# A change to a kernel

A Trainium2 kernel in raw Bass. Each change is traced through the code before it is run; then its result is given, and at the end why.

## The inputs

From the reference program:

~~~python
D_MODEL = 1024
BATCH = 1
SEQ = 256
DEPTH = 2
MEM_LEN = 256
DA_HEADS = 8
DA_HEAD_DIM = 64
DA_V_DIM = 2 * DA_HEAD_DIM
DA_WIDTH = DA_HEADS * DA_V_DIM
QK_WIDTH = DA_HEADS * 2 * DA_HEAD_DIM
LAMBDA_INIT_SCALE = 0.1
CONV_WIDTH = 512
CONV_K = 3
MEM_HEADS = 4
MEM_HEAD_DIM = 128
MEM_WIDTH = MEM_HEADS * MEM_HEAD_DIM
N_BRANCH = 3
ROPE_THETA = 10000.0
Q_BLOCK = 128
N_EXPERTS = 16
N_GROUPS = 4
EXPERTS_PER_GROUP = N_EXPERTS // N_GROUPS
TOP_K = 2
D_FF_EXPERT = 512
EXPERT_BLOCK = 128
LN_EPS = 1e-5
RMS_EPS = 1e-5
DEEPNORM_ALPHA = (2 * DEPTH) ** 0.25
DEEPNORM_BETA = (8 * DEPTH) ** -0.25
IN_SIZES = (QK_WIDTH, QK_WIDTH, DA_WIDTH, CONV_WIDTH, CONV_WIDTH, CONV_WIDTH, MEM_WIDTH, N_BRANCH * D_MODEL)
IN_COLS = sum(IN_SIZES)
IN_SPLITS = tuple(sum(IN_SIZES[:i + 1]) for i in range(len(IN_SIZES) - 1))
CTX_LEN = 256
GRID_W = 64
HEAD_DIM = 64
A_Q_HEADS = 6
A_KV_HEADS = 2
F_GROUPS = 4
F_GROUP_CH = 64
C_Q_HEADS = 6
C_KV_HEADS = 2
WINDOW = 128
NORM_EPS = 1e-6
def setup_inputs(seed=0):
    out = dict(first_inputs(seed))
    for name, value in second_inputs(seed + 1).items():
        if name != "x":
            out[name + "_2"] = value
    return out
def setup_inputs(seed=0):
    import zlib
    import numpy as np
    out = dict(_drawn_inputs(seed))
    spreads = {}
    factors = {'mem': 3.428,
     'lambda_q1': 8.0,
     'lambda_k1': 2.909,
     'lambda_q2': 6.58,
     'lambda_k2': 6.841,
     'diff_subln_g': 8.0,
     'w_mem_kv': 3.347,
     'w_br_mem': 3.481,
     'router_bias': 8.0,
     'b_ada_2': 3.621,
     'g_mix_2': 4.895,
     'q_norm_2': 8.0,
     'k_norm_2': 8.0,
     'sink_2': 8.0}
    for name, (base, spread) in spreads.items():
        noise = np.random.default_rng([zlib.crc32(name.encode()), seed]).standard_normal(out[name].shape)
        drawn = base * np.exp(spread * noise) if base else spread * noise
        out[name] = __import__('jax').numpy.asarray(drawn.astype(out[name].dtype))
    for name, factor in factors.items():
        out[name] = (out[name] * factor).astype(out[name].dtype)
    return out
~~~

## The kernel

This version passes the check below. Parts that the changes do not touch are left out, as marked.

~~~python
from contextlib import ExitStack, contextmanager
import math
import concourse.bass as bass
from concourse import mybir
ALU = mybir.AluOpType
ACT = mybir.ActivationFunctionType
F32 = mybir.dt.float32
I32 = mybir.dt.int32
AX_X = mybir.AxisListType.X
P = 128
D = 1024
DC = D // P
T = 256
TC = T // P
DEPTH = 2
# ... lines 16 to 19 left out
TAPS = 3
EXPERTS = 16
PER_GROUP = 4
# ... lines 23 to 28 stand in the diff
TILE = 4096
HALF = T * D // P // 2
NEG = -1e30
# ... lines 32 to 36 left out
NORM_EPS = 1e-6
# ... lines 38 to 52 left out
class Counts:
    def __init__(self, engine):
        self.engine, self.k, self.loops = engine, {}, []
    def value(self, name):
        v = self.k.get(name, 0)
        for var, steps in self.loops:
            if steps.get(name, 0):
                v = var * steps[name] + v
        return v
    def next(self, name, n=1):
        self.k[name] = self.k.get(name, 0) + n
        return self.value(name)
# ... lines 65 to 68 left out
        before = dict(self.k)
# ... lines 70 to 79 left out
def build(nc, a, out):
    ctx = ExitStack()
    with ctx:
        def sb(name, shape, dt=F32):
            return ctx.enter_context(nc.sbuf_tensor(name, shape, dt))
        def sem(name):
            return ctx.enter_context(nc.semaphore(name))
# ... lines 87 to 90 left out
        s_loaded = [sem(f"slot{i}_loaded") for i in range(RING)]
        s_free = sem("slots_free")
        s_full = {"act": sem("psum_full_for_act"), "dve": sem("psum_full_for_dve")}
# ... lines 94 to 110 left out
        s_square = sem("squares_ready")
        s_var = sem("variance_ready")
        s_sqrt = sem("root_ready")
        s_scaled = sem("normalised_ready")
        s_norm = sem("norm_out_ready")
# ... lines 116 to 121 left out
        s_sig = sem("sigmoid_ready")
# ... lines 123 to 126 left out
        s_tables2 = sem("second_tables_loaded")
        s_final = sem("out_tile_ready")
        s_out = sem("out_written")
# ... lines 130 to 135 stand in the diff
        AR = sb("arena", [P, 18432])
        ident = sb("ident", [P, P])
        ones = sb("ones", [P, P])
        mean_d = sb("mean_d", [P, P])
        mean_v = sb("mean_v", [P, P])
        mean_h = sb("mean_h", [P, P])
        before = sb("before", [P, P])
# ... lines 143 to 149 left out
        ada = sb("ada", [P, DEPTH, 48, 2])
# ... lines 151 to 157 left out
        picks = sb("picks", [P, 2])
        neglam = sb("neglam", [P, DEPTH])
        subg = sb("subg", [P, DEPTH])
        qk_norm = sb("qk_norm", [P, 2, DEPTH])
# ... lines 162 to 167 stand in the diff
                n *= s
            v = AR[:, start:start + n]
            if len(shape) == 2:
                v = v.rearrange("p (a b) -> p a b", a=shape[0])
            elif len(shape) == 3:
                v = v.rearrange("p (a b c) -> p a b c", a=shape[0], b=shape[1])
            return v
# ... lines 175 to 211 left out
        h2 = view(0, DC, 2 * T)
# ... lines 213 to 217 left out
        root2 = view(13824, 2 * T)
        squares_h = view(12288, 4, 2 * T)
        four = view(16384, 2, 2 * T)
        tmp3, tmp4 = view(17408, T), view(17664, T)
        sq2 = view(4096, DC, 2 * T)
# ... lines 223 to 228 stand in the diff
        banks = ctx.enter_context(nc.psum_tensor("banks", [P, 8, 512], F32))
        bank = [banks[:, i, :] for i in range(8)]
        block = ctx.enter_context(nc.Block())
        def lncol(which, l, c, n=1):
            return vecA[:, ds(16 * which + 8 * l + c, n)]
# ... lines 234 to 236 left out
        def _(sp):
            C = Counts("sp")
            for n in ("x", "mem", "ctx_2"):
                sp.dma_start(raw[n], a[n].rearrange("(c p) d -> p c d", p=P)).then_inc(s_inputs, 16)
# ... lines 241 to 253 stand in the diff
                tile(block_of("w_br_conv", l))
                for c in (0, 1):
                    tile(block_of("w_mem_kv", l * 2 + c))
# ... lines 257 to 271 left out
                if l == DEPTH - 1:
                    sp.dma_start(dftL, a["dft_tokens"]).then_inc(s_tables2, 16)
                    sp.dma_start(memT[:, 4:7, :], a["dft_channels_rope"]).then_inc(s_tables2, 16)
                sp.wait_ge(s_rounds, C.next("rounds"))
# ... lines 276 to 282 stand in the diff
                            base = (l * (T // SLOTS - 1) + rd - 1) * PAIRS + pr
                            for i, name in enumerate(("w_exp_gate", "w_exp_up", "w_exp_down")):
                                for e in range(2):
                                    src = block_of(name, l * EXPERTS + pr * 2 + e)
                                    dst = ring[:, 2 * i + e, :]
                                    sp.dma_start(dst, src).then_inc(o_loaded, 16)
                            sp.wait_ge(o_loaded, base * 96 + 96)
                            settle(sp)
                            sp.wait_ge(o_used, base + 1)
# ... lines 292 to 308 stand in the diff
            sp.wait_ge(s_out, 16 * TC)
        @block.gpsimd
        def _(pool):
# ... lines 312 to 365 left out
        def _(pe):
            C = Counts("pe")
            last = {}
            at = [0]
            turn = {"act": 0, "dve": 0}
            unsent = [0]
            def mm(out, weights, moving, start, stop, more=False):
                ins = nc.tensor.matmul(out, weights, moving, start=start, stop=stop)
                if unsent[0] and (more or not stop):
                    ins.then_inc(s_free, unsent[0])
                    unsent[0] = 0
                return ins
            def release():
                if unsent[0]:
                    pe.drain().then_inc(s_free, unsent[0])
                    unsent[0] = 0
            def free(b):
                if b in last:
                    pe.wait_ge(*last.pop(b))
            def full(ins, b, who):
                ins.then_inc(s_full[who], 1)
                last[b] = (s_read[who], C.next("read_" + who))
            def wait_read(who):
                pe.wait_ge(s_read[who], C.value("read_" + who))
            def all_read():
# ... lines 391 to 394 left out
                last.clear()
            def ring_bank(who):
                b = (0 if who == "act" else 2) + turn[who] % 2
# ... lines 398 to 405 stand in the diff
            def used(n=1):
                unsent[0] += n
            def slot(s, k, n):
                return ring[:, s, 0:k * n].rearrange("p (k n) -> p k n", k=k)
            def feature_product(w, chunk, src, nt, who, kc=DC, normed=False):
                b = ring_bank(who)
                for k in range(kc):
                    if normed:
                        pe.wait_ge(s_norm, C.next("norm"))
                    ins = mm(bank[b][:, 0:nt], w[:, k, chunk * P:chunk * P + P], src[:, k, 0:nt],
                             start=(k == 0), stop=(k == kc - 1))
                full(ins, b, who)
# ... lines 418 to 437 left out
            def norm_sums(chunks, nt, mat, b, each=None):
                free(b)
                for c, ch in enumerate(chunks):
                    if each:
                        pe.wait_ge(each, C.next("square"))
# ... lines 443 to 450 left out
            def square_step(squares, c, nt, b):
                pe.wait_ge(s_square, C.next("square"))
                sum_step(squares[:, c, 0:nt], c, nt, b)
# ... lines 454 to 606 left out
            for l in range(DEPTH):
# ... lines 608 to 641 left out
                exped, copied, summed = {}, {}, None
                for s in range(len(UNITS1) + 3):
# ... lines 644 to 661 left out
                    if summed:
                        fold(summed)
                        summed = None
# ... lines 665 to 683 left out
                    if s in ADA_STEPS:
                        partial_sums()
                        summed = last[0]
# ... lines 687 to 727 left out
                for k in range(DC):
                    pe.wait_ge(s_norm, C.next("norm"))
# ... lines 730 to 750 left out
                more = pe.value_load(rounds_i[0:1, 0:1])
# ... lines 752 to 758 left out
                with pe.Else():
                    pe.drain().then_inc(o_used, PAIRS * N_OVER)
                    pe.sem_inc(s_full["act"], OVER_INC["full_act"] * N_OVER)
                    pe.sem_inc(s_full["dve"], OVER_INC["full_dve"] * N_OVER)
# ... lines 763 to 766 left out
            pe.wait_ge(s_norm, C.next("norm", DC))
            all_read()
# ... lines 769 to 774 stand in the diff
                def turned_values(kind):
# ... lines 776 to 782 stand in the diff
                        evicted[n] = last[(turn["act"] - 1) % 2]
                        if n == 4:
# ... lines 785 to 801 left out
                def tokens(i):
# ... lines 803 to 815 left out
                for s in range(len(units) + 3):
                    if s < len(units):
                        kind, hp, qb, k0, n = units[s]
# ... lines 819 to 849 left out
                    if 0 <= s - 3 < len(units):
                        kind, hp, qb, k0, n = units[s - 3]
                        b = HEADS_OUT[s % 2]
                        pe.wait_ge(*copied.pop(s - 3))
                        free(b)
                        for k in range(n):
                            for par in range(2):
                                kv = (2 * hp + par) // 3
                                ins = mm(bank[b][64 * par:64 * par + 64, 0:P],
                                         vt2[:, kind, k0 + k, 64 * kv:64 * kv + 64],
                                         probT2[(s - 3) % 2][:, par, k * P:k * P + P], start=(k == 0), stop=(k == n - 1))
# ... lines 861 to 867 stand in the diff
                            for i, k in enumerate((0, 1, 2, 3, 4, 5, 6, 7)):
                                if i == 0:
# ... lines 870 to 873 left out
                                    pe.wait_ge(*out_of[1])
                                ins = mm(bank[b][:, 0:nt], w[:, k, 0:P], h2[:, k, 0:nt], start=(i == 0), stop=(i == 7))
# ... lines 876 to 917 stand in the diff
                transposes([h2[:, c0 + j, tc * P:tc * P + P] for j in range(4)], ring_bank("act"), "act")
            all_read()
        @block.scalar
        def _(act):
            C = Counts("act")
            turn = [0]
            fn = nc.scalar.activation
            rows = [(stackA, 16 * i, 16, a[n].rearrange("l (c p) -> (l c) p", p=P)) for i, n in
# ... lines 926 to 932 left out
            for st, r0, n, src in rows:
                act.dma_start(st[r0:r0 + n, :], src).then_inc(s_params, 16)
            for i, n in enumerate(("q_norm_2", "k_norm_2")):
                for half in range(2):
                    act.dma_start(stackC[42 + 2 * i:44 + 2 * i, 64 * half:64 * half + 64], a[n]).then_inc(s_params, 16)
# ... lines 938 to 945 left out
            def take():
                act.wait_ge(s_full["act"], C.next("full_act"))
# ... lines 948 to 950 left out
            def done(ins):
                ins.then_inc(s_read["act"], 1)
            def copy_chunk(dst, n=T, func=ACT.Copy, scale=1.0):
                done(fn(dst, take()[:, 0:n], func, scale=scale))
            def squares(chunks):
                for dst, src in chunks:
                    fn(dst, src, ACT.Square).then_inc(s_square, 1)
            def root(dst):
                act.wait_ge(s_var, C.next("var"))
                fn(dst, dst, ACT.Sqrt).then_inc(s_sqrt, 1)
# ... lines 961 to 963 left out
            def layer_norm(src, which, l):
                table_of(ACT.Sqrt)
                for c in range(0, DC, 2):
                    act.wait_ge(s_centred, C.next("centred"))
                    fn(sq1[:, c:c + 2, :], src[:, c:c + 2, :], ACT.Square).then_inc(s_square, 2)
                root(root1)
                for c in range(DC):
                    act.wait_ge(s_scaled, C.next("scaled"))
# ... lines 972 to 1017 left out
            for l in range(DEPTH):
# ... lines 1019 to 1034 left out
                for s in range(len(UNITS1) + 2):
                    if 0 <= s - 2:
                        what, _, n = UNITS1[s - 2]
# ... lines 1038 to 1040 left out
                    if s < len(UNITS1):
                        n, o = UNITS1[s][2] * P, 8 * (s % 2)
                        act.wait_ge(s_max, C.next("max"))
                        for c in range(2):
                            ins = fn(probs1[s % 2][:, c, 0:n], bank[SCORE_BANKS[s % 2] + c][:, 0:n], ACT.Exp,
                                     bias=tiny[:, o + c:o + c + 1], accum_out=tiny[:, o + 2 + c:o + 3 + c])
                        ins.then_inc(s_exp, 1)
                    if s in ADA_STEPS:
                        act.wait_ge(s_full["act"], C.next("full_act"))
# ... lines 1050 to 1077 left out
                more = act.value_load(rounds_i[0:1, 0:1])
# ... lines 1079 to 1083 left out
                with act.Else():
                    act.drain().then_inc(s_sig, PAIRS * N_OVER)
                    act.sem_inc(s_read["act"], OVER_INC["read_act"] * N_OVER)
                layer_norm(acc, 2, l)
            def squares2(dst, nt, wait):
                for c in range(DC):
                    if wait:
                        act.wait_ge(s_scaled, C.next("scaled"))
                    fn(dst[:, c, 0:nt], X[:, c, 0:nt], ACT.Square).then_inc(s_square, 1)
            def modulate(nt, shift):
                root(root2[:, 0:nt])
                for c in range(DC):
                    act.wait_ge(s_scaled, C.next("scaled"))
                    for j in range(nt // T):
# ... lines 1098 to 1103 stand in the diff
                nt = tokens2(l)
                modulate(2 * T, lambda c, j: ada[:, l, c, j:j + 1])
                def raw_copy(n):
                    copy_chunk(pj[:, n, 0:proj_tokens(l, n)], proj_tokens(l, n), scale=0.125 if n in (5, 6, 7) else 1.0)
# ... lines 1108 to 1112 left out
                for n in range(4):
                    m = proj_tokens(l, n)
                    fn(squares_h[:, n, 0:m], pj[:, n, 0:m], ACT.Square).then_inc(s_square, 1)
# ... lines 1116 to 1127 left out
                for s in range(len(units) + 2):
                    what, i = fourier.get(s, (None, 0))
                    if what == "channels":
                        for g in range(2):
                            b = (0, 1)[g] if i == 0 else SCORE_BANKS[len(units) % 2] + g
                            act.wait_ge(s_full["act"], C.next("full_act"))
                            done(nc.scalar.copy(four[:, g, :], bank[b][:]))
                    if 0 <= s - 2:
                        n = units[s - 2][4] * P
                        act.wait_ge(s_full["act"], C.next("full_act"))
                        done(nc.scalar.copy(probT2[s % 2][:, :, 0:n], banks[:, TURNED:TURNED + 2, 0:n]))
                    if s < len(units):
                        kind, n, o = units[s][0], units[s][4] * P, 8 * (s % 2)
                        act.wait_ge(s_max, C.next("max"))
                        for par in range(2):
                            ins = fn(probs2[s % 2][:, par, 0:n], banks[:, SCORE_BANKS[s % 2] + par, 0:n], ACT.Exp,
                                     bias=tiny[:, o + par:o + par + 1], accum_out=tiny[:, o + 2 + par:o + 3 + par])
                        if kind:
# ... lines 1146 to 1151 stand in the diff
                    if i >= 2:
                        act.wait_ge(s_ff_read, C.next("ff_read"))
                    fn(sig2[:, i % 2, 0:nt], b[:, 0:nt], ACT.Sigmoid).then_inc(s_sig, 1)
# ... lines 1155 to 1162 left out
        def _(dve):
# ... lines 1164 to 1166 left out
            tt, tsc, stt, drain = v.tensor_tensor, v.tensor_scalar, v.scalar_tensor_tensor, v.drain
            def take():
                dve.wait_ge(s_full["dve"], C.next("full_dve"))
# ... lines 1170 to 1172 left out
            def filled():
                dve.wait_ge(s_full["dve"], C.next("full_dve"))
            def done(ins):
                ins.then_inc(s_read["dve"], 1)
# ... lines 1177 to 1181 left out
            def variance(b, dst, eps, w):
                filled()
                done(tsc(dst, bank[b][:, 0:w], eps, None, ALU.add))
                drain().then_inc(s_var, 1)
            def inverse(dst):
                dve.wait_ge(s_sqrt, C.next("sqrt"))
                v.reciprocal(dst, dst)
                drain()
            def layer_norm(src):
# ... lines 1191 to 1200 left out
                for c in range(DC):
                    tt(src[:, c, :], src[:, c, :], root1, ALU.mult).then_inc(s_scaled, 1)
                dve.wait_ge(s_norm, C.next("norm", DC))
# ... lines 1204 to 1293 left out
            for l in range(DEPTH):
# ... lines 1295 to 1393 left out
                wide = lambda ap, n: ap.unsqueeze(2).to_broadcast([P, ap.shape[1], n])
# ... lines 1395 to 1477 left out
                more = dve.value_load(rounds_i[0:1, 0:1])
# ... lines 1479 to 1492 left out
            def rms(nt, which, l, scale0, b=0):
                for c in range(DC):
                    if scale0 is not None:
                        tsc(gmod[:, c, :], ada[:, l, scale0 + c, :], 1.0, lncol(which, l, c), ALU.add, ALU.mult)
                variance(b, root2[:, 0:nt], NORM_EPS, nt)
                inverse(root2[:, 0:nt])
                for c in range(DC):
                    if scale0 is not None:
                        tt(h2[:, c, 0:nt], X[:, c, 0:nt], root2[:, 0:nt], ALU.mult).then_inc(s_scaled, 1)
# ... lines 1502 to 1510 stand in the diff
                for n in range(4):
                    m = proj_tokens(l, n)
                    inverse(squares_h[:, n, 0:m])
                    stt(pj[:, n, 0:m], pj[:, n, 0:m], qk_norm[:, n // 3, l:l + 1], squares_h[:, n, 0:m], ALU.mult, ALU.mult)
# ... lines 1515 to 1531 left out
                for s in range(len(units) + 3):
                    if s < len(units):
                        kind, hp, qb, k0, n = units[s]
# ... lines 1535 to 1565 left out
                    if 0 <= s - 3:
                        kind, hp, qb = units[s - 3][0:3]
                        filled()
                        done(v.tensor_copy(h2[:, (0, 5)[kind] + hp, qb * P:qb * P + P], bank[HEADS_OUT[s % 2]][:, 0:P]))
                def gated_residual(c, b, g0):
                    for j in range(nt // T):
                        ins = stt(X[:, c, j * T:j * T + T], b[:, j * T:j * T + T], ada[:, l, g0 + c, j:j + 1],
# ... lines 1573 to 1581 stand in the diff
                    drain()
                    b = take()
                    done(tt(ff[:, i, 0:nt], ff[:, i, 0:nt], b[:, 0:nt], ALU.mult))
# ... lines 1585 to 1588 left out
def _constants(np):
# ... lines 1590 to 1592 left out
    at = 2 * np.pi * (np.outer(t, t) % T) / T
    norm = 1.0 / math.sqrt(T * 64)
    tokens = np.stack([f[c * P:(c + 1) * P] for f in (np.cos(at), -np.sin(at)) for c in range(TC)], axis=1) * norm
# ... lines 1596 to 1605 left out
    sin = np.concatenate([np.sin(ang), -np.sin(ang)] * 2)[:, None]
    return {"inv_freq": inv_freq, "dft_tokens": tokens.astype(np.float32),
            "dft_channels_rope": np.concatenate([channels, cos, sin], axis=1).astype(np.float32)}
# ... lines 1609 to 1622 stand in the diff
            for k0 in range(0, k // P, rows):
# ... lines 1624 to 1636 stand in the diff
        arrays[f"in_{name}"] = value
        aps[name] = nc.dram_tensor(f"in_{name}", value.shape, mybir.dt.from_np(value.dtype), kind="ExternalInput").ap()
    out = nc.dram_tensor("out_x", (T, D), F32, kind="ExternalOutput").ap()
# ... lines 1640 to 1642 left out
~~~

## The check

Each version is built for the chip and then run in the instruction-level simulator with its race detector on. The run must end, and the outputs must be finite and agree with the reference within bounds. A version can fail by a data race, a semaphore race, a deadlock, NaN or inf, wrong values, a read of memory that it has not written, or a refusal by the build. The simulator fills memory that was never written with NaN and refuses most reads of bytes that still belong to an earlier tile.

## Change 1, to the kernel above

~~~diff
--- before.py
+++ after.py
@@ -23,6 +23,12 @@
 FF1 = 512
 FF2 = 2816
 FC2 = FF2 // P
+FU2 = FC2 // 2
+FK2 = FC2 // 2
+KH = DC // 2
+DOWN_SLOTS = (2, 0, 1, 5)
+SUM_BANK = 7
+LATE_SLOTS = [(2, 0, 1, 3, 4, 5)[i % 6] for i in range(3 + 2 + FU2 + DC)]
 SLOTS = 64
 PAIRS = EXPERTS // 2
 RING = 6
@@ -130,6 +136,12 @@
         s_settled = sem("settled")
         o_loaded = sem("overflow_weights_loaded")
         o_used = sem("overflow_weights_used")
+        s_first = sem("first_product_copied")
+        s_wsum = sem("weight_sums_ready")
+        s_tsum = sem("token_sums_ready")
+        s_x_gate = sem("token_gate_ready")
+        s_ctx_gate = sem("context_gate_ready")
+        s_ff_half = sem("ff_half_written")
         ring = sb("ring", [P, RING, TILE])
         X = sb("X", [P, DC, 2 * T])
         memT = sb("memT", [P, DC, T])
@@ -162,6 +174,7 @@
         gmod = sb("gmod", [P, DC, 2])
         tiny = sb("tiny", [P, 64])
         rounds_i = sb("rounds_i", [1, 1], I32)
+        wsums = sb("wsums", [P, 3 * FK2 * P])
         def view(start, *shape):
             n = 1
             for s in shape:
@@ -223,6 +236,21 @@
         ff = view(4096, FC2, 2 * T)
         sig2 = view(15360, 2, 2 * T)
         out_tok = view(4096, TC, D)
+        ring_flat = ring[:].rearrange("p s n -> p (s n)")
+        def spare(start, *shape):
+            n = 1
+            for k in shape:
+                n *= k
+            v = ring_flat[:, 3 * TILE + start:3 * TILE + start + n]
+            return v.rearrange("p (a b) -> p a b", a=shape[0]) if len(shape) == 2 else v
+        ff_t1, ff_t2, ff_t4 = (spare(FK2 * T * i, FK2, T) for i in range(3))
+        h_t1, h_t2, h_t4 = (spare(3 * FK2 * T + KH * T * i, KH, T) for i in range(3))
+        down_late = 3 * FK2 * T - 2 * TILE
+        sum2, sum3, sum4 = (wsums[:, KH * 2 * P * i:KH * 2 * P * (i + 1)].rearrange("p (k n) -> p k n", k=KH)
+                            for i in range(3))
+        dsum2, dsum3, dsum4 = (wsums[:, FK2 * P * i:FK2 * P * (i + 1)].rearrange("p (k n) -> p k n", k=FK2)
+                               for i in range(3))
+        first_p, u_two, u_three, ctx_gate = (view(16384 + 512 * i, 512) for i in range(4))
         dftL = memT[:, 0:4, :]
         dftC = memT[:, 4, :]
         cos2, sin2 = memT[:, 5, :], memT[:, 6, :]
@@ -241,13 +269,15 @@
             sp.sem_inc(s_free, RING)
             sp.wait_ge(s_params, PARAM_DMAS * 16)
             at = [0]
+            held_by = {s: s - RING for s in range(RING)}
             def block_of(name, row):
                 return a[name][ds(row, 1)].rearrange("a p n -> (a p) n")
-            def tile(src):
-                s = at[0] % RING
+            def tile(src, slot=None, start=0):
+                s = at[0] % RING if slot is None else slot
+                sp.wait_ge(s_free, RING + held_by[s] + 1)
+                held_by[s] = at[0]
                 at[0] += 1
-                sp.wait_ge(s_free, C.next("free"))
-                sp.dma_start(ring[:, s, 0:src.shape[1]], src).then_inc(s_loaded[s], 16)
+                sp.dma_start(ring[:, s, start:start + src.shape[1]], src).then_inc(s_loaded[s], 16)
             for l in range(DEPTH):
                 for c in (0, 1, 2, 3, 4, 5, 6, 7, 8, 12, 13):
                     tile(block_of("w_in", l * 16 + c))
@@ -276,7 +306,7 @@
                 settle(sp)
                 more = sp.value_load(rounds_i[0:1, 0:1])
                 with sp.If(more >= 1):
-                    sp.wait_ge(s_free, C.value("free") + RING)
+                    sp.wait_ge(s_free, at[0] + RING)
                     settle(sp)
                     with sp.Fori(1, T // SLOTS) as rd:
                         with sp.Fori(0, PAIRS) as pr:
@@ -292,17 +322,26 @@
                             settle(sp)
                 with sp.Else():
                     sp.sem_inc(o_loaded, 96 * PAIRS * (T // SLOTS - 1))
-            for l in range(DEPTH):
-                for c in range(3):
-                    tile(a["w_in_2"][3 * l + c])
-                for c in range(2):
-                    tile(a["w_out_2"][2 * l + c])
-                for c in range(6):
-                    n = DC * min(512, FF2 - 512 * c)
-                    tile(a["w_gate_2"][6 * l + c, :, 0:n])
-                    tile(a["w_up_2"][6 * l + c, :, 0:n])
-                for c in range(6):
-                    tile(a["w_down_2"][6 * l + c, :, 0:512 * min(8, FC2 - 8 * (c % 3))])
+            for c in range(3):
+                tile(a["w_in_2"][c], c)
+            for c in range(2):
+                tile(a["w_out_2"][c], 3 + c)
+            for u in range(FU2):
+                tile(a["w_ffn_2"][u], u % 3)
+            held_by[5] = at[0] - 1
+            for i in range(DC):
+                s = DOWN_SLOTS[i % 4]
+                tile(a["w_down_2"][i], s, down_late if s == 5 else 0)
+            held_by[3] = held_by[4] = at[0] - 1
+            late = list(LATE_SLOTS)
+            for c in range(3):
+                tile(a["w_in_2"][3 + c], late.pop(0))
+            for c in range(2):
+                tile(a["w_out_2"][2 + c], late.pop(0))
+            for u in range(FU2):
+                tile(a["w_ffn_2"][FU2 + u], late.pop(0))
+            for i in range(DC):
+                tile(a["w_down_2"][DC + i], late.pop(0))
             for n in range(TC):
                 sp.wait_ge(s_final, n + 1)
                 sp.dma_start(out[P * n:P * n + P, :], view(4096 + D * n, D)).then_inc(s_out, 16)
@@ -398,8 +437,8 @@
                 turn[who] += 1
                 free(b)
                 return b
-            def next_tile():
-                s = at[0] % RING
+            def next_tile(slot=None):
+                s = at[0] % RING if slot is None else slot
                 at[0] += 1
                 pe.wait_ge(s_loaded[s], C.next(f"loaded{s}", 16))
                 return s
@@ -769,6 +808,83 @@
             pe.wait_ge(s_tables2, 32)
             for c in range(DC):
                 square_step(h2, c, 2 * T, 0)
+            def seven_products():
+                hx, hc = h2[:, :, 0:T], h2[:, :, T:2 * T]
+                for u in range(FU2):
+                    w = slot(next_tile(u % 3), DC, 4 * P)
+                    def gate_up(b, weights, tokens, each=None):
+                        free(b)
+                        for c in range(2):
+                            for k in range(KH):
+                                if each and c == 0:
+                                    pe.wait_ge(*each())
+                                ins = mm(bank[b][:, c * T:c * T + T], weights[:, k, c * P:c * P + P], tokens[:, k, :],
+                                         start=(k == 0), stop=(k == KH - 1))
+                        return ins
+                    normed = (lambda: (s_norm, C.next("norm"))) if u == 0 else None
+                    summed = (lambda: (s_tsum, C.next("tsum"))) if u == 0 else None
+                    gate_up(0, w[:, 0:KH, 0:2 * P], hx[:, 0:KH, :], normed).then_inc(s_full["act"], 1)
+                    last[0] = (s_first, C.next("first"))
+                    if u == 0:
+                        full(gate_up(1, w[:, KH:DC, 0:2 * P], hx[:, KH:DC, :], normed), 1, "dve")
+                    pe.wait_ge(s_wsum, C.next("wsum"))
+                    full(gate_up(5, sum2, h_t2, summed), 5, "dve")
+                    if u == 0:
+                        pe.wait_ge(s_tsum, C.next("tsum"))
+                    full(gate_up(6, sum3, hc[:, 0:KH, :]), 6, "dve")
+                    full(gate_up(4, w[:, 0:KH, 2 * P:4 * P], h_t1), 4, "dve")
+                    if u:
+                        full(gate_up(1, w[:, KH:DC, 0:2 * P], hx[:, KH:DC, :]), 1, "dve")
+                    if u == 0:
+                        pe.wait_ge(s_tsum, C.next("tsum"))
+                    full(gate_up(3, w[:, KH:DC, 2 * P:4 * P], h_t4), 3, "dve")
+                    pe.wait_ge(s_wsum, C.next("wsum"))
+                    full(gate_up(2, sum4, hc[:, KH:DC, :]), 2, "dve")
+                    used()
+                C.next("norm", DC)
+                fx, fc = ff[:, :, 0:T], ff[:, :, T:2 * T]
+                for u in range(DC // 2):
+                    s = [next_tile(DOWN_SLOTS[(2 * u + half) % 4]) for half in range(2)]
+                    wa, wb = (ring[:, i, (down_late if i == 5 else 0):(down_late if i == 5 else 0) + FK2 * 2 * P]
+                              .rearrange("p (k n) -> p k n", k=FK2) for i in s)
+                    def down(b, weights, tokens):
+                        free(b)
+                        for k in range(FK2):
+                            ins = mm(bank[b][:, 0:T], weights[:, k, :], tokens[:, k, :],
+                                     start=(k == 0), stop=(k == FK2 - 1))
+                        return ins
+                    if u == 0:
+                        pe.wait_ge(s_ff_half, 2 * FU2 - 1)
+                    down(0, wa[:, :, 0:P], fx[:, 0:FK2, :]).then_inc(s_full["act"], 1)
+                    last[0] = (s_first, C.next("first"))
+                    if u == 0:
+                        full(down(1, wb[:, :, 0:P], fx[:, FK2:FC2, :]), 1, "dve")
+                        pe.wait_ge(s_tsum, C.next("tsum", FU2 - FU2 // 2))
+                    pe.wait_ge(s_wsum, C.next("wsum"))
+                    full(down(5, dsum2, ff_t2), 5, "dve")
+                    full(down(6, dsum3, fc[:, 0:FK2, :]), 6, "dve")
+                    full(down(4, wa[:, :, P:2 * P], ff_t1), 4, "dve")
+                    if u:
+                        full(down(1, wb[:, :, 0:P], fx[:, FK2:FC2, :]), 1, "dve")
+                    full(down(3, wb[:, :, P:2 * P], ff_t4), 3, "dve")
+                    used(2)
+                    pe.wait_ge(s_wsum, C.next("wsum"))
+                    full(down(2, dsum4, fc[:, FK2:FC2, :]), 2, "dve")
+                    if u:
+                        for c in (2 * u - 1, 2 * u - 2):
+                            square_down(c)
+                for c in (DC - 1, DC - 2):
+                    square_down(c)
+            downs = [0]
+            def square_down(c):
+                if downs[0] == 0:
+                    free(SUM_BANK)
+                pe.wait_ge(s_square, C.next("square"))
+                ins = mm(bank[SUM_BANK][:], mean_d[:], h2[:, c, :], start=(downs[0] == 0), stop=(downs[0] == DC - 1))
+                downs[0] += 1
+                if downs[0] == DC:
+                    full(ins, SUM_BANK, "dve")
+            late = list(LATE_SLOTS)
             for l in range(DEPTH):
                 nt = tokens2(l)
                 evicted = {}
@@ -776,7 +892,7 @@
                     pe.wait_ge(*evicted[V_AT[kind]])
                     transposes([pj[:, V_AT[kind], k * P:k * P + P] for k in range(4)], ring_bank("act"), "act")
                 for t in range(3):
-                    w = slot(next_tile(), DC, 512)
+                    w = slot(next_tile(late.pop(0) if l else t), DC, 512)
                     for c in range(4):
                         n = 4 * t + c
                         feature_product(w, c, h2, proj_tokens(l, n), "act", normed=(n == 0))
@@ -861,7 +977,7 @@
                         full(ins, b, "dve")
                         out_of[kind] = last[b]
                 for t in range(2):
-                    w = slot(next_tile(), DC, 512)
+                    w = slot(next_tile(late.pop(0) if l else 3 + t), DC, 512)
                     for c in range(4):
                         if t + c == 0:
                             b = ring_bank("dve")
@@ -876,42 +992,39 @@
                             full(ins, b, "dve")
                         else:
                             feature_product(w, c, h2, nt, "dve")
-                            square_step(sq2, 4 * t + c - 1, nt, 4)
+                            square_step(sq2, 4 * t + c - 1, nt, SUM_BANK)
                     used()
-                square_step(sq2, DC - 1, nt, 4)
-                for t in range(6):
-                    width = min(512, FF2 - 512 * t)
-                    wg, wu = (slot(next_tile(), DC, width) for _ in range(2))
-                    for c in range(width // P):
+                square_step(sq2, DC - 1, nt, SUM_BANK)
+                if l == 0:
+                    seven_products()
+                    continue
+                for u in range(FU2):
+                    w = slot(next_tile(late.pop(0)), DC, 512)
+                    for c in range(2):
                         b = ring_bank("act")
                         for k in range(DC):
-                            if t + c == 0:
+                            if u + c == 0:
                                 pe.wait_ge(s_norm, C.next("norm"))
-                            ins = mm(bank[b][:, 0:nt], wg[:, k, c * P:c * P + P], h2[:, k, 0:nt],
+                            ins = mm(bank[b][:, 0:nt], w[:, k, c * P:c * P + P], h2[:, k, 0:nt],
                                      start=(k == 0), stop=(k == DC - 1))
                         ins.then_inc(s_full["act"], 1)
                         last[b] = (s_ff_read, C.next("ff_read"))
-                        feature_product(wu, c, h2, nt, "dve")
+                        feature_product(w, 2 + c, h2, nt, "dve")
+                    used()
+                wait_read("dve")
+                for u in range(DC // 2):
+                    w = [slot(next_tile(late.pop(0)), FK2, 2 * P) for half in range(2)]
+                    for c in range(2):
+                        n = 2 * u + c
+                        free(4 + n % 4)
+                        for k in range(FC2):
+                            ins = mm(bank[4 + n % 4][:, 0:nt], w[k // FK2][:, k % FK2, c * P:c * P + P], ff[:, k, 0:nt],
+                                     start=(k == 0), stop=(k == FC2 - 1))
+                        full(ins, 4 + n % 4, "dve")
+                        if n:
+                            square_step(h2, n - 1, nt, 0)
                     used(2)
-                wait_read("dve")
-                for half in range(2):
-                    for c in range(4):
-                        free(4 + c)
-                    for k0 in range(0, FC2, 8):
-                        kn = min(8, FC2 - k0)
-                        w = slot(next_tile(), kn, 512)
-                        for k in range(kn):
-                            for c in range(4):
-                                ins = mm(bank[4 + c][:, 0:nt], w[:, k, c * P:c * P + P], ff[:, k0 + k, 0:nt],
-                                         start=(k0 + k == 0), stop=(k0 + k == FC2 - 1))
-                                if k0 + k == FC2 - 1:
-                                    full(ins, 4 + c, "dve")
-                        used()
-                        if half and k0 == 0:
-                            for c in range(4):
-                                square_step(h2, c, nt, 0)
-                for c in range(4, DC):
-                    square_step(h2, c, nt, 0)
+                square_step(h2, DC - 1, nt, 0)
             pe.wait_ge(s_norm, C.next("norm", DC))
             for i in range(4):
                 tc, c0 = divmod(4 * i, DC)
@@ -1098,6 +1211,38 @@
                         ins = fn(h2[:, c, j * T:j * T + T], h2[:, c, j * T:j * T + T], ACT.Identity,
                                  scale=gmod[:, c, j:j + 1], bias=shift(c, j))
                     ins.then_inc(s_norm, 1)
+            def seven_products():
+                def modulated(c, j):
+                    act.wait_ge(s_scaled, C.next("scaled"))
+                    x_ = h2[:, c, j * T:j * T + T]
+                    fn(x_, x_, ACT.Identity, scale=gmod[:, c, j:j + 1], bias=ada[:, 0, 24 + c, j:j + 1]).then_inc(s_norm, 1)
+                def first_copied(n):
+                    act.wait_ge(s_full["act"], C.next("full_act"))
+                    nc.scalar.copy(first_p[:, 0:n], bank[0][:, 0:n]).then_inc(s_first, 1)
+                for j in range(2):
+                    root(root2[:, j * T:j * T + T])
+                for c in range(DC):
+                    modulated(c, 0)
+                first_copied(512)
+                for k in range(KH):
+                    for c in (k, k + KH):
+                        modulated(c, 1)
+                for u in range(FU2):
+                    if u:
+                        first_copied(512)
+                    act.wait_ge(s_x_gate, C.next("x_gate"))
+                    if u:
+                        act.wait_ge(s_ff_half, C.next("ff_half"))
+                    fn(sig2[:, 0, :], first_p, ACT.Sigmoid).then_inc(s_sig, 1)
+                    act.wait_ge(s_ctx_gate, C.next("ctx_gate"))
+                    if u:
+                        act.wait_ge(s_ff_half, C.next("ff_half"))
+                    fn(sig2[:, 1, :], ctx_gate, ACT.Sigmoid).then_inc(s_sig, 1)
+                for u in range(DC // 2):
+                    first_copied(T)
+                    for c in (2 * u + 1, 2 * u):
+                        act.wait_ge(s_scaled, C.next("scaled"))
+                        fn(h2[:, c, :], X[:, c, :], ACT.Square).then_inc(s_square, 1)
             act.drain()
             squares2(h2, 2 * T, False)
             for l in range(DEPTH):
@@ -1146,6 +1291,9 @@
                             ins = fn(tiny[:, o + 6:o + 8], tiny[:, o + 6:o + 8], ACT.Exp)
                         ins.then_inc(s_exp, 1)
                 squares2(sq2, nt, True)
+                if l == 0:
+                    seven_products()
+                    continue
                 modulate(nt, lambda c, j: ada[:, l, 24 + c, j:j + 1])
                 for i in range(FC2):
                     b = take()
@@ -1502,9 +1650,182 @@
                     else:
                         stt(h2[:, c, 0:nt], X[:, c, 0:nt], lncol(which, 0, c), root2[:, 0:nt], ALU.mult, ALU.mult) \
                             .then_inc(s_norm, 1)
+            before2 = DEPTH * 84
+            def held(u):
+                s_ = u % 3
+                dve.wait_ge(s_loaded[s_], 16 * (before2 // RING + 1 + u // 3 + 1))
+                return ring[:, s_, :].rearrange("p (k n) -> p k n", k=DC)
+            def sums_but_last(w):
+                a11, a21, a22 = w[:, 0:KH, 0:2 * P], w[:, 0:KH, 2 * P:4 * P], w[:, KH:DC, 2 * P:4 * P]
+                tt(sum3, a11, a21, ALU.subtract)
+                drain()
+                tt(a21, a21, a22, ALU.add)
+                drain()
+                tt(sum2, a21, a11, ALU.subtract)
+                drain().then_inc(s_wsum, 1)
+            def last_sum(w):
+                tt(sum4, w[:, KH:DC, 0:2 * P], sum2, ALU.subtract)
+                drain().then_inc(s_wsum, 1)
+            def first_sums():
+                w = held(0)
+                sums_but_last(w)
+                last_sum(w)
+            def seven_products():
+                hx, hc = h2[:, :, 0:T], h2[:, :, T:2 * T]
+                fx, fc = ff[:, :, 0:T], ff[:, :, T:2 * T]
+                pair = lambda b: bank[b][:].rearrange("p (c t) -> p c t", c=2)
+                wide = lambda ap: ap.rearrange("p (c t) -> p c t", c=2)
+                for c in range(DC):
+                    tsc(gmod[:, c, :], ada[:, 0, 32 + c, :], 1.0, lncol(5, 0, c), ALU.add, ALU.mult)
+                filled()
+                tsc(root2[:, 0:T], bank[SUM_BANK][:, 0:T], NORM_EPS, None, ALU.add)
+                drain().then_inc(s_var, 1)
+                done(tsc(root2[:, T:2 * T], bank[SUM_BANK][:, T:2 * T], NORM_EPS, None, ALU.add))
+                drain().then_inc(s_var, 1)
+                inverse(root2[:, 0:T])
+                for c in range(DC):
+                    tt(hx[:, c, :], X[:, c, 0:T], root2[:, 0:T], ALU.mult).then_inc(s_scaled, 1)
+                inverse(root2[:, T:2 * T])
+                dve.wait_ge(s_norm, C.next("norm", DC))
+                dve.wait_ge(s_free, RING + before2)
+                def part_sums(k):
+                    dve.wait_ge(s_norm, C.next("norm", 2))
+                    tt(h_t1[:, k, :], hc[:, k, :], hx[:, k, :], ALU.subtract)
+                    drain()
+                    tt(h_t2[:, k, :], hc[:, k + KH, :], h_t1[:, k, :], ALU.subtract)
+                    drain().then_inc(s_tsum, 1)
+                for k in range(KH):
+                    for c in (k, k + KH):
+                        tt(hc[:, c, :], X[:, c, T:2 * T], root2[:, T:2 * T], ALU.mult).then_inc(s_scaled, 1)
+                    if k:
+                        part_sums(k - 1)
+                part_sums(KH - 1)
+                tt(hc[:, 0:KH, :], hc[:, KH:DC, :], hc[:, 0:KH, :], ALU.subtract)
+                drain().then_inc(s_tsum, 1)
+                tt(h_t4, hx[:, KH:DC, :], h_t2, ALU.subtract)
+                drain().then_inc(s_tsum, 1)
+                for u in range(FU2):
+                    c = 2 * u
+                    dve.wait_ge(s_first, C.next("first"))
+                    if u == 0:
+                        filled()
+                    filled()
+                    done(tt(u_two, first_p, bank[5][:], ALU.add))
+                    drain()
+                    filled()
+                    done(tt(u_three, u_two, bank[6][:], ALU.add))
+                    drain()
+                    if u < FU2 - 1:
+                        w = held(u + 1)
+                        sums_but_last(w)
+                    filled()
+                    tt(fc[:, c:c + 2, :], wide(u_three), pair(4), ALU.add)
+                    done(tt(u_two, u_two, bank[4][:], ALU.add))
+                    if u:
+                        filled()
+                    done(tt(first_p, first_p, bank[1][:], ALU.add))
+                    drain().then_inc(s_x_gate, 1)
+                    filled()
+                    done(tt(fx[:, c:c + 2, :], wide(u_three), pair(3), ALU.add))
+                    dve.wait_ge(s_sig, C.next("sig"))
+                    tt(sig2[:, 0, :], sig2[:, 0, :], first_p, ALU.mult)
+                    drain()
+                    tt(fx[:, c:c + 2, :], fx[:, c:c + 2, :], wide(sig2[:, 0, :]), ALU.mult)
+                    drain().then_inc(s_ff_half, 1)
+                    filled()
+                    done(tt(ctx_gate, u_two, bank[2][:], ALU.add))
+                    drain().then_inc(s_ctx_gate, 1)
+                    if u < FU2 - 1:
+                        last_sum(w)
+                    dve.wait_ge(s_sig, C.next("sig"))
+                    tt(sig2[:, 1, :], sig2[:, 1, :], ctx_gate, ALU.mult)
+                    drain()
+                    tt(fc[:, c:c + 2, :], fc[:, c:c + 2, :], wide(sig2[:, 1, :]), ALU.mult)
+                    drain().then_inc(s_ff_half, 1)
+                    if u == FU2 // 2:
+                        dve.wait_ge(s_free, RING + before2 + 5)
+                    if u >= FU2 // 2:
+                        k0, k1 = max(0, c - FK2), c + 2 - FK2
+                        low, high = slice(k0, k1), slice(k0 + FK2, k1 + FK2)
+                        tt(ff_t1[:, low, :], fc[:, low, :], fx[:, low, :], ALU.subtract)
+                        drain()
+                        tt(ff_t2[:, low, :], fc[:, high, :], ff_t1[:, low, :], ALU.subtract)
+                        tt(fc[:, low, :], fc[:, high, :], fc[:, low, :], ALU.subtract)
+                        drain()
+                        tt(ff_t4[:, low, :], fx[:, high, :], ff_t2[:, low, :], ALU.subtract)
+                        drain().then_inc(s_tsum, 1)
+                def held_down(u):
+                    views = []
+                    for half in range(2):
+                        i = 2 * u + half
+                        s_, start = DOWN_SLOTS[i % 4], 0
+                        if s_ == 5:
+                            start = down_late
+                            loads = before2 // RING + i // 4 + 1
+                        else:
+                            loads = before2 // RING + 1 + (FU2 + 2 - s_) // 3 + i // 4 + 1
+                        dve.wait_ge(s_loaded[s_], 16 * loads)
+                        views.append(ring[:, s_, start:start + FK2 * 2 * P].rearrange("p (k n) -> p k n", k=FK2))
+                    return views
+                def down_sums(w):
+                    wa, wb = w
+                    a11, a21, a22 = wa[:, :, 0:P], wa[:, :, P:2 * P], wb[:, :, P:2 * P]
+                    tt(dsum3, a11, a21, ALU.subtract)
+                    drain()
+                    tt(a21, a21, a22, ALU.add)
+                    drain()
+                    tt(dsum2, a21, a11, ALU.subtract)
+                    drain().then_inc(s_wsum, 1)
+                def last_down_sum(w):
+                    tt(dsum4, w[1][:, :, 0:P], dsum2, ALU.subtract)
+                    drain().then_inc(s_wsum, 1)
+                def gated(c, j, src):
+                    x_ = X[:, c, j * T:j * T + T]
+                    return stt(x_, src, ada[:, 0, 40 + c, j:j + 1], x_, ALU.mult, ALU.add)
+                w = held_down(0)
+                down_sums(w)
+                last_down_sum(w)
+                for u in range(DC // 2):
+                    p1, u2, u3 = first_p[:, 0:T], u_two[:, 0:T], u_three[:, 0:T]
+                    more = u < DC // 2 - 1
+                    product = lambda b: bank[b][:, 0:T]
+                    dve.wait_ge(s_first, C.next("first"))
+                    if u == 0:
+                        filled()
+                    filled()
+                    done(tt(u2, p1, product(5), ALU.add))
+                    drain()
+                    filled()
+                    done(tt(u3, u2, product(6), ALU.add))
+                    drain()
+                    if more:
+                        w = held_down(u + 1)
+                        down_sums(w)
+                    filled()
+                    tt(ctx_gate[:, 0:T], u3, product(4), ALU.add)
+                    done(tt(u2, u2, product(4), ALU.add))
+                    drain()
+                    gated(2 * u + 1, 1, ctx_gate[:, 0:T])
+                    if u:
+                        filled()
+                    done(tt(p1, p1, product(1), ALU.add))
+                    drain()
+                    gated(2 * u, 0, p1)
+                    filled()
+                    done(tt(u3, u3, product(3), ALU.add))
+                    drain()
+                    gated(2 * u + 1, 0, u3)
+                    drain().then_inc(s_scaled, 1)
+                    filled()
+                    done(tt(u2, u2, product(2), ALU.add))
+                    drain()
+                    gated(2 * u, 1, u2)
+                    drain().then_inc(s_scaled, 1)
+                    if more:
+                        last_down_sum(w)
             for l in range(DEPTH):
                 nt = tokens2(l)
-                rms(2 * T, 4, l, 8)
+                rms(2 * T, 4, l, 8, SUM_BANK if l else 0)
                 for n in range(4):
                     m = proj_tokens(l, n)
                     variance(4 + n % 2, squares_h[:, n, 0:m], NORM_EPS, m)
@@ -1573,9 +1894,14 @@
                                   X[:, c, j * T:j * T + T], ALU.mult, ALU.add)
                     done(ins)
                     drain().then_inc(s_scaled, 1)
+                if l == 0:
+                    first_sums()
                 for c in range(DC):
                     gated_residual(c, take(), 16)
-                rms(nt, 5, l, 32, 4)
+                if l == 0:
+                    seven_products()
+                    continue
+                rms(nt, 5, l, 32, SUM_BANK)
                 for i in range(FC2):
                     dve.wait_ge(s_sig, C.next("sig"))
                     tt(ff[:, i, 0:nt], sig2[:, i % 2, 0:nt], bank[i % 2][:, 0:nt], ALU.mult).then_inc(s_ff_read, 1)
@@ -1609,14 +1935,14 @@
 IN_2_ORDER = (0, 1, 2, 3, 10, 7, 8, 9, 4, 11, 5, 6)
 TILED = {"w_in": 512, "w_mem_kv": 512, "w_br_attn": 512, "w_br_conv": D, "w_br_mem": D, "w_out": 512, "w_ada_2": 512,
          "w_exp_gate": FF1, "w_exp_up": FF1, "w_exp_down": D, "w_in_2": 512, "w_out_2": 512,
-         "w_gate_2": 512, "w_up_2": 512, "w_down_2": 512}
+         "w_down_2": 2 * P}
 def _by_tile(np, name, w):
     width = TILED[name]
     k, n = w.shape[-2:]
     w = w.reshape(-1, k // P, P, n)
     if name == "w_in_2":
         w = np.concatenate([w[..., c * P:c * P + P] for c in IN_2_ORDER], axis=-1)
-    rows = 8 if name == "w_down_2" else k // P
+    rows = FK2 if name == "w_down_2" else k // P
     tiles = []
     for m in w:
         for c in range(0, n, width):
@@ -1624,13 +1950,18 @@
                 t = m[k0:k0 + rows, :, c:c + width].transpose(1, 0, 2).reshape(P, -1)
                 tiles.append(np.pad(t, ((0, 0), (0, rows * width - t.shape[1]))))
     return np.stack(tiles)
+def _gates_and_ups(np, gate, up):
+    w = np.stack([gate.reshape(DEPTH, DC, P, FU2, 2 * P), up.reshape(DEPTH, DC, P, FU2, 2 * P)], axis=4)
+    return np.ascontiguousarray(w.transpose(0, 3, 2, 1, 4, 5)).reshape(DEPTH * FU2, P, TILE)
 def kernel(**inputs):
     import numpy as np
     import concourse.bacc as bacc
     from concourse.bass_utils import run_bass_kernel_spmd as run
-    nc = bacc.Bacc("TRN2", target_bir_lowering=False, num_devices=1)
+    nc = bacc.Bacc("TRN2", target_bir_lowering=False, num_devices=1, dynamic_dma_scratch_size=1024)
     shapes = {"x": (T, D), "mem": (T, D), "ctx_2": (T, D)}
     arrays, aps = {}, {}
+    inputs = dict(inputs)
+    inputs["w_ffn_2"] = _gates_and_ups(np, np.asarray(inputs.pop("w_gate_2")), np.asarray(inputs.pop("w_up_2")))
     for name, value in {**inputs, **_constants(np)}.items():
         value = np.ascontiguousarray(value)
         value = _by_tile(np, name, value) if name in TILED else value.reshape(shapes.get(name, value.shape))
~~~

### Trace

1. Hunks in order.
 - Constants: FU2=11, FK2=11, KH=4, SUM_BANK=7, DOWN_SLOTS, 24 LATE_SLOTS.
 - Six new semaphores, and `wsums` (4224 floats).
 - Views: `spare` over ring slots 3-5, `first_p`/`u_two`/`u_three`/`ctx_gate` at arena 16384-18432.
 - SP: `tile` with an explicit slot and `held_by`, a new layer-2 load list.
 - PE: `next_tile(slot)`, `seven_products`, `square_down`, second-layer loops, squares summed in bank 7.
 - ACT: `seven_products`, called for l=0.
 - DVE: `held`, sum helpers, `seven_products`, `first_sums`, and `rms` bank arguments.
 - Host: `_gates_and_ups`, `w_down_2` width 256 with 11 rows, DMA scratch 1024.

2. Space. `wsums` adds 16,896 B per partition. If the scratch falls from 16,384 to 1,024 B, 15,360 B come back, a net growth of 1,536 B. Visible large buffers: arena 73,728, ring 98,304, X 16,384, memT 8,192, six square matrices 3,072, wsums 16,896, ada 768, in all 217,344 B of 229,376. Several buffers are declared in omitted lines, so the total cannot be formed; nothing printed shows an overflow.

3. Views. `ff_t1..4` take 3*2816=8448 floats and `h_t1..4` take 3072, ending at 11520 of 12288. `down_late`=256 puts the slot-5 down tile at spare 8448-11264, over h_t only, not over `ff_t4`. Sum views: 3*1024 and 3*1408=4224 fit. `first_p` and its neighbours lie above sig2 (15360-16384). `root2` at 13824 is ff chunk 19, written only at u=9, long after root2 is read. These close.

4. Slots. Old tile i waited for i+1; the new wait `RING + held_by[s] + 1` gives 6+(i-6)+1, the same. `before2`=168 and 168%6=0, so slot 0 holds tile 168, slots 3 and 4 hold 171 and 172, and ffn tiles are 173-183 in slots 0-2. `held(0)` waits 16*(28+1+0+1)=480: 28 old loads, one w_in, one ffn, correct if 84 tiles per layer holds; the omitted list cannot be summed here. `held_down`: slot 2 adds (11+2-2)//3=3 ffn loads (u=2,5,8), slots 0 and 1 add 4, slot 5 adds none. All agree with the SP list. `held_by[5]=183` keeps the slot-5 down tile away from h_t until the ffn tiles are freed. `held_by[3]=held_by[4]=191` protects ff_t until all down products that read it are issued and released.

5. Weight sums. PE waits s_wsum 2u+1 and 2u+2 at unit u; DVE gives 2 in `first_sums`, then one each from `sums_but_last` and `last_sum` in trip u for u+1. Can sum2 be overwritten while product 5 reads it? DVE writes the next sums after the `filled()` calls for banks 5 and 6, and sum4 after the one for bank 2. Closed.

6. PSUM counts. At u=0 PE fills 1,5,6,4,3,2, while DVE's `done` order is 5,6,4,1,3,2. Bank 1 records read n+1 although its `done` is the fourth. At u=1 PE passes `free(4)` (n+4) before product 1, so bank 1 has been read. Later trips use 5,6,4,1,3,2 on both sides. In bank 0 the next trip waits s_first, incremented by the ACT copy itself. Each gate/up bank holds two groups, finished one after the other; the second start clears bits, not data, by the Trainium skill's "PSUM" page. Each new VectorE `tt` takes at most one PSUM input. These close.

7. Gates and tail. ACT's copy into `first_p` for u+1 follows its ctx_gate wait of u, which DVE raises after it has multiplied sig2 by first_p. `2*FU2-1`=21 is the x half of u=10. Token sums for down run at u=5..10, six increments against `FU2 - FU2//2`=6; u=5 covers k 0:1, u=10 covers 9:11, both available. s_scaled pairs match ACT's squares order (2u+1, 2u), and square_down consumes them in the same order.

8. The new `s_norm` waits on DVE. Before this block, layer 0 calls `rms(2 * T, 4, l, 8, ...)`. For that call ACT runs `modulate(2 * T, ...)`, whose `ins.then_inc(s_norm, 1)` runs eight times. Does DVE's own counter take note? `rms` is printed in full: it increments s_scaled in this form and has no `C.next("norm")`. The only printed DVE advance is `dve.wait_ge(s_norm, C.next("norm", DC))` in `layer_norm`, which belongs to the first half. Let N be s_norm after the first half, with DVE's counter at N at most.
 - After rms 4, s_norm is N+8. PE's counter is N+8, since feature_product with `normed=(n == 0)` takes eight.
 - In `seven_products`, `dve.wait_ge(s_norm, C.next("norm", DC))` asks for N+8, met already; the hx modulation brings N+9..N+16.
 - `part_sums(0)` asks for N+10, meant to mean hc chunks 0 and 4 modulated. Those are really increments N+17 and N+18.
 - k=1 asks for N+12, k=2 for N+14, and `part_sums(3)` for N+16, which even at the end proves only hx.

9. Is the shortage covered by another order? DVE writes hc chunks 0,4,1,5 with s_scaled increments and then enters part_sums(0). ACT must finish eight hx chunks, wait in `first_copied(512)` for PE's whole product in bank 0, and only then run `modulated(0, 1)` in place on hc[0]. No other DVE wait in this stretch covers it: `s_free >= RING + before2` speaks only of first-half tiles, and s_sqrt was met before. So `tt(h_t1[:, k, :], hc[:, k, :], hx[:, k, :], ALU.subtract)` reads hc[0] while ACT's write of the same bytes is unordered. `tt(hc[:, 0:KH, :], hc[:, KH:DC, :], hc[:, 0:KH, :], ...)` also writes bytes ACT still has to rewrite. At N+10 the read of hx[0] is ordered only by count N+9, so with k=0 it is covered; the hc reads are not. The Trainium skill's "Architecture" page calls the engines independent processors ordered only by semaphores, so the gap is real.

10. Could omitted DVE lines advance the counter? Lines 1515-1531 and 1535-1565 are not printed, and an advance of eight there would repair the count. Nothing printed needs one: the second half's DVE code formerly never waited on s_norm. The verdict rests on the printed lines.

11. Deadlock check of the same spot: too low a wait cannot block, and PE's tsum counts (4, then 5, then 6) are supplied. PE's `C.next("norm", DC)` after the ffn loop accounts properly for the second eight.

12. Ranking. The DVE reads and writes of hc against ACT's in-place modulation come first, on nearly every schedule, since ACT stands behind a whole PE product. Wrong values would follow from the same reads, but the unordered access is met sooner. Space in omitted declarations is a lesser risk. The expected outcome is a data race on the context half of h2.

Verdict before the run: it fails with a data race (chance of passing: 20 in 100).

### Result

The version failed with a data race.

~~~text
RaceCondition: Single-core race (core 0)
READ(arena) without proper synchronization with prior op WRITE(arena) which is DVE instruction #1190, but this READ is only synchronized with DVE instructions through #1189.
Prior Instruction I-12588 : DVE TensorTensor wait:S[slots_free]>=174 out=[dt.float32@arena_set+256:[[18432, 128], [1, 256]]] in=[dt.float32@X_set+256:[[4096, 128], [1, 256]], dt.float32@arena_set+14080:[[18432, 128], [1, 256]]] op=AluOpType.mult  update:S[normalised_ready]++1
Current Instruction I-12593 : DVE TensorTensor wait:S[norm_out_ready]>=42 out=[dt.float32@ring_set+20736:[[24576, 128], [1, 256]]] in=[dt.float32@arena_set+256:[[18432, 128], [1, 256]], dt.float32@arena_set:[[18432, 128], [1, 256]]] op=AluOpType.subtract 
~~~

## Trying a fix

Step 8 found it. The reader I-12593 is `part_sums(0)`; its `S[norm_out_ready]>=42` is N+10 with N=32. The writer I-12588 is DVE's own scaling of hc[0], which ACT modulates afterwards. The eight increments of rms 4 must be counted, making this wait 50.

~~~diff
--- before.py
+++ after.py
@@ -1687,5 +1687,5 @@
                     tt(hx[:, c, :], X[:, c, 0:T], root2[:, 0:T], ALU.mult).then_inc(s_scaled, 1)
                 inverse(root2[:, T:2 * T])
-                dve.wait_ge(s_norm, C.next("norm", DC))
+                dve.wait_ge(s_norm, C.next("norm", 2 * DC))
                 dve.wait_ge(s_free, RING + before2)
                 def part_sums(k):
~~~

The first wait becomes 48, all of hx modulated, and `part_sums` asks for 50, 52, 54 and 56, each covering its two hc chunks and, through ACT's s_scaled waits, DVE's own writes. No cycle arises: ACT needs only bank 0's product over hx, and PE's tsum waits come later. The slot, bank and sum counts recount correctly. The main risk is a later fault that this early stop hid. Chance of passing: 77 in 100.

The patched version passed the check.

The run confirms that the raised count removes the race; the patched version was not run on a chip. It is a cure. It gives up the overlap of DVE's hc scaling with ACT's hx modulation, since the wait for 48 stands before that scaling. The forecast's "ACT needs only bank 0's product over hx" is too narrow: `modulated` also waits for s_scaled. Counting the eight beside `rms(2 * T, 4, l, 8, ...)` would serve too.

## Why change 1 failed

A wait for at least a count proves only that so many increments have come, not that the one the author meant is among them. Before the change DVE needed no such wait there: the printed second-half DVE code read no modulated chunk of h2, and PE took them through its own counter.

A chip would be harmed. ACT modulates hc only after `first_copied(512)`, so DVE would likely sum unmodulated data. For the named pair alone, the Trainium skill's "VectorE" page says that in its measured cases one intervening DVE op removed the stale read, and here three multiplies stand between the two.

The trace in hindsight. The forecast was right, and steps 8 and 9 decided it. Step 9 described ACT's write against DVE's read; the message names DVE's own multiply instead; the missing wait on ACT's later increment would have ordered that write too.

Step 10 left open whether unprinted DVE lines advance the counter by eight. The pass of the patched version settles that they do not: with eight more, the wait in front of the hc scaling would ask for N+24, which needs the hc modulations that can only follow that scaling, and the run would deadlock.

The printed `S[slots_free]>=174` is only `RING + before2`, with the 84 written into the code, so it does not test step 4's assumption of 84 tiles per layer; the pass with the same `before2` supports it. Step 2's open space total is settled for the build, since both versions got past it. No second fault was named.

To carry over. When an engine begins waiting on a shared semaphore through its own running counter, add up every increment that any engine, itself included, made on it since that counter last moved, including phases in which this engine never waited. Then check which increment each wait value really names.
